# A change to a kernel

A Trainium2 kernel in raw Bass for eight cores. Each change is traced through the code before it is run; then its result is given, and at the end why.

## The inputs

From the reference program:

~~~python
D_MODEL = 1024
BATCH = 1
SEQ = 512
DEPTH = 1
CONV_GROUPS = 8
ATTN_HEADS = 8
HEAD_DIM = D_MODEL // (CONV_GROUPS + ATTN_HEADS)
CONV_WIDTH = CONV_GROUPS * HEAD_DIM
ATTN_WIDTH = ATTN_HEADS * HEAD_DIM
MIX_WIDTH = CONV_WIDTH + ATTN_WIDTH
IN_WIDTH = 3 * CONV_WIDTH + 3 * ATTN_WIDTH
CONV_K = 3
MOBA_BLOCK = 256
MOBA_TOPK = 3
ATTN_Q_CHUNK = 64
PEER_HEADS = 8
PEER_NKEYS = 128
PEER_N_EXPERTS = PEER_NKEYS * PEER_NKEYS
PEER_DKEY = 256
PEER_TOPK = 16
PEER_TOKEN_CHUNK = 128
NORM_EPS = 1e-6
NEG_INF = -1e30
kernel_name = "hybrid_conv_moba_peer_block"
_drawn_inputs = setup_inputs
def setup_inputs(seed: int = 0) -> dict:
    key = jax.random.key(seed)
    ks = jax.random.split(key, 16)
    D = D_MODEL
    def nrm(k, shape, scale):
        return jax.random.normal(k, shape, jnp.float32) * scale
    return {
        "x": nrm(ks[0], (BATCH, SEQ, D), 1.0),
        "c": nrm(ks[1], (BATCH, D), 1.0),
        "ada_w": nrm(ks[2], (DEPTH, D, 6 * D), 0.5 * D ** -0.5),
        "ada_b": nrm(ks[3], (DEPTH, 6 * D), 0.02),
        "mix_pre_gain": 1.0 + nrm(ks[4], (DEPTH, D), 0.02),
        "mix_post_gain": 1.0 + nrm(ks[5], (DEPTH, D), 0.02),
        "w_in": nrm(ks[6], (DEPTH, D, IN_WIDTH), D ** -0.5),
        "conv_w": nrm(ks[7], (DEPTH, CONV_K, CONV_WIDTH), CONV_K ** -0.5),
        "group_gain": 1.0 + nrm(ks[8], (DEPTH, MIX_WIDTH), 0.02),
        "w_out": nrm(ks[9], (DEPTH, MIX_WIDTH, D), MIX_WIDTH ** -0.5),
        "ffn_pre_gain": 1.0 + nrm(ks[10], (DEPTH, D), 0.02),
        "ffn_post_gain": 1.0 + nrm(ks[11], (DEPTH, D), 0.02),
        "peer_wq": nrm(ks[12], (DEPTH, D, PEER_HEADS * PEER_DKEY), D ** -0.5),
        "peer_keys": nrm(ks[13], (DEPTH, PEER_HEADS, 2, PEER_NKEYS, PEER_DKEY // 2), (PEER_DKEY // 2) ** -0.5),
        "peer_u": nrm(ks[14], (DEPTH, PEER_N_EXPERTS, D), D ** -0.5),
        "peer_v": nrm(ks[15], (DEPTH, PEER_N_EXPERTS, D), D ** -0.5),
    }
def setup_inputs(seed=0):
    import zlib
    import numpy as np
    out = dict(_drawn_inputs(seed))
    spreads = {}
    factors = {}
    for name, (base, spread) in spreads.items():
        noise = np.random.default_rng([zlib.crc32(name.encode()), seed]).standard_normal(out[name].shape)
        drawn = base * np.exp(spread * noise) if base else spread * noise
        out[name] = __import__('jax').numpy.asarray(drawn.astype(out[name].dtype))
    for name, factor in factors.items():
        out[name] = (out[name] * factor).astype(out[name].dtype)
    return out
~~~

## The kernel

This version passes the check below. Parts that the changes do not touch are left out, as marked.

~~~python
from contextlib import ExitStack
import numpy as np
import concourse.bass as bass
from concourse import mybir
from concourse.alu_op_type import AluOpType as ALU
ACT = mybir.ActivationFunctionType
F32 = mybir.dt.float32
F16 = mybir.dt.float16
BF16 = mybir.dt.bfloat16
U32 = mybir.dt.uint32
AX = mybir.AxisListType
CORES = 8
P = 128
D = 1024
T = 512
OWN = T // CORES
HALO = 2
KC = D // P
TT = T // P
BANK = 512
HD = 64
HEADS = 8
PAIRS = HEADS // 2
CONV = 512
HALF = D // 2
GROUPS = D // HD
PH = 8
PG = PH // 2
NK = 128
K16 = 16
EPS = 1e-6
NEG = -1e30
LOG_EXP_TABLES = 6
W_SCALE = 256.0
PG1, PG1P, PGG, PG2, PG2P, PB, PC, PL, NPAR = 0, 8, 16, 24, 32, 40, 88, 96, 97
SH1, SC1, GT1, SH2, SC2, GT2 = (8 * j for j in range(6))
SLOT = 2048
STREAM = ([("ada", SC1), ("ada", SH1), ("k", 0), ("v", 0), ("ada", SC1 + 2), ("ada", SH1 + 2),
           ("ada", SC1 + 4), ("ada", SH1 + 4), ("k", 1), ("v", 1), ("ada", SC1 + 6), ("ada", SH1 + 6)]
          + [("gb", 0), ("q", 0), ("gb", 1), ("q", 1)] + [("ada", GT1 + 2 * j) for j in range(4)]
          + [("gc", 0), ("gc", 1), ("hx", 0), ("hx", 1)] + [("ada", SC2 + 2 * j) for j in range(4)]
          + [("wout", j) for j in (0, 2, 1, 3)] + [("ada", SH2 + 2 * j) for j in range(4)]
          + [("wq", j) for j in (0, 4, 1, 5, 2, 6, 3, 7)] + [("ada", GT2 + 2 * j) for j in range(4)])
WIN_COL = {"gb": 0, "gc": 512, "hx": 1024, "q": 1536, "k": 2048, "v": 2560}
SLOT_AT = {s: n for n, s in enumerate(STREAM)}
RING = 12
ADA_SEEN = list(np.cumsum([2 * (kind == "ada") for kind, _ in STREAM]))
W_SEEN = list(np.cumsum([kind != "ada" for kind, _ in STREAM]))
ROWS = PG * 2 * K16
PQ_COLS = (slice(0, 2 * P), slice(2 * P, 4 * P), slice(4 * P, 8 * P))
PQ_HEADS = ((0,), (1,), (2, 3))
GRING = 2 * RING
class Chain:
    def __init__(self, eng, sem):
        self.eng, self.sem, self.n = eng, sem, 0
    def mark(self, ins):
        self.n += 1
        ins.then_inc(self.sem, 1)
        return self.n
    def settle(self, n=None):
        self.eng.wait_ge(self.sem, self.n if n is None else n)
    def link(self, ins):
        self.mark(ins)
        self.settle()
def build(nc, xT, par, conv_row, mask_row, keys, stream, u, v, out):
    with ExitStack() as ctx:
        def sb(name, shape, dt=F32):
            return ctx.enter_context(nc.sbuf_tensor(name, shape, dt))
        def sem(name):
            return ctx.enter_context(nc.semaphore(name))
        psum = ctx.enter_context(nc.psum_tensor("psum", [P, 8 * BANK], F32))
        def bank(b, n=1):
            return psum[:, BANK * b:BANK * (b + n)]
        ring = sb("ring", [P, RING, SLOT])
        hT = sb("hT", [P, KC, T])
        sq = sb("sq", [P, 2, T])
# ... lines 77 to 94 left out
        twins = sb("twins", [P, P])
# ... lines 96 to 102 left out
        conv_u = sb("conv_u", [P, 4, CONV])
# ... lines 104 to 121 left out
        top_v = sb("top_v", [P, 2, K16])
        top_i = sb("top_i", [P, 2, K16], U32)
        top_f = sb("top_f", [P, 2, K16])
        work = sb("work", [P, 2, NK])
        cand, cand2 = conv_w[:, 0, 0:256], conv_w[:, 0, 256:512]
        hot = conv_w[:, 1, 0:256].rearrange("p (h k a) -> p h k a", h=2, a=K16)
        best_v = sb("best_v", [P, PG, K16])
        best_p = sb("best_p", [P, K16], U32)
        rank = sb("rank", [P, 2, K16], U32)
        sel = sb("sel", [P, 2, K16])
        row_idx = sb("row_idx", [P, PG, K16], U32)
        neg_best = sb("neg_best", [P, PG])
        gate = sb("gate", [P, PG, K16])
        gate_sum = sb("gate_sum", [P, PG])
        dots = sb("dots", [P, PG, K16])
        gelu = sb("gelu", [P, PG, K16])
        w_row = sb("w_row", [P, PG, K16])
        w_diag = conv_u[:, :, :].rearrange("p a b -> p (a b)").rearrange("p (r k t) -> p r k t", r=2, k=K16)
        s_x = [sem(f"x_in{j}") for j in range(KC // 2)]
        s_par, s_conv_in, s_mask, s_keys = (sem(n) for n in ("params_in", "conv_taps_in", "mask_in", "keys_in"))
        s_slot = [sem(f"slot_in{j}") for j in range(RING)]
        s_const = sem("consts_ready")
        s_silu = sem("silu_ready")
        s_spread = sem("consts_spread")
        s_siluc = sem("silu_rows_ready")
        s_taps = sem("conv_taps_ready")
        s_own = sem("own_x_ready")
# ... lines 149 to 195 left out
        s_h2T = sem("h2T_ready")
        s_twin = sem("h2_twinned")
        s_qdone = sem("first_peer_q_done")
        s_pq = sem("peer_q_ready")
        s_pqtr = sem("peer_q_transposed")
        s_pqT = sem("peer_qT_ready")
        s_ps = sem("peer_scores_ready")
        s_idx = sem("row_indices_ready")
        s_gate = sem("gate_exp_ready")
        s_gath = [sem(f"row_in{j}") for j in range(GRING)]
        s_dot = sem("dot_ready")
        s_gelu = sem("gelu_ready")
        s_wd = sem("weights_ready")
        s_vacc = sem("v_row_added")
        s_fin = sem("out_ready")
        s_out = sem("out_stored")
        s_dve = sem("dve_chain")
        s_act = sem("act_chain")
        s_pool = sem("pool_chain")
        def landed(eng, kind, j):
            n = SLOT_AT[(kind, j)]
            eng.wait_ge(s_slot[n % RING], 16 * (n // RING + 1))
            return ring[:, n % RING, :]
        def low_part(w):
            return w[:, 0:SLOT // 2].bitcast(F16)
        def row_buffer(n):
            n %= GRING
            return ring[:, n // 2, D * (n % 2):D * (n % 2) + D]
        def row_in(eng, n):
            eng.wait_ge(s_gath[n % GRING], 16 * (n // GRING + 1))
            return row_buffer(n)
        def gather_number(g, which, k):
            return (2 * g + which) * K16 + k
        KEY_BANK, VALUE_BANK, ATT_BANK, PROB_BANK = (4, 5, 6, 7), (0, 1, 2, 3), (0, 1, 2, 3), (0, 1, 2, 3)
        SILU_BANK, TAP_BANK, OWN_BANK = 1, (3, 4, 5), 6
        STAT_BANK, GBQ_BANK, QT_BANK, GC_BANK, HX_BANK, CONV_BANK, PV_BANK = 0, 4, 5, 6, 7, 4, 5
        YT_BANK, MIX_BANK, SUM_BANK, ROW_BANK, H2T_BANK, TWIN_BANK = (6, 7), 4, 5, (0, 1, 2, 3), 6, 0
        PQ_BANK, PQT_BANK, SCORE_BANK, V_BANK, LAST_SUM_BANK = (4, 7, 3), (2, 6, 2), (5, 4, 7, 2), 6, 5
        block = ctx.enter_context(nc.Block())
        @block.sync
        def _(sp):
            for j in range(KC // 2):
                sp.dma_start(hT[:, 2 * j:2 * j + 2, :], xT[:, 2 * j:2 * j + 2, :]).then_inc(s_x[j], 16)
            for n, (kind, j) in enumerate(STREAM):
                if n >= RING:
                    if STREAM[n - RING][0] == "ada":
                        sp.wait_ge(s_ada, int(ADA_SEEN[n - RING]))
                    else:
                        sp.wait_ge(s_wused, int(W_SEEN[n - RING]))
                sp.dma_start(ring[:, n % RING, :], stream[n]).then_inc(s_slot[n % RING], 16)
                if (kind, j) == ("ada", GT1 + 6):
                    sp.dma_start(keys_sb[:, :, :], keys).then_inc(s_keys, 16)
            sp.wait_ge(s_fin, 1)
            sp.dma_start(out[:, 0:HALF // 2], tmp[:, 0:HALF // 2]).then_inc(s_out, 16)
            sp.wait_ge(s_out, 32)
        @block.gpsimd
        def _(pool):
            ch = Chain(pool, s_pool)
            ch.link(pool.memset(ones[:, :], 1.0))
            ch.link(pool.memset(eps_sb[:, :], EPS))
            ch.link(pool.memset(q_blk[:, :, :], 0.0))
            ch.link(pool.memset(ident[:, :], 0.0))
            ch.link(pool.affine_select(out=ident[:, :], in_=ident[:, :], compare_op=ALU.not_equal, fill=1.0,
                                       base=0, pattern=[[-1, P]], channel_multiplier=1))
            for a in range(2):
                ch.link(pool.tensor_tensor(out=twins[:, OWN * a:OWN * a + OWN], in0=ident[:, 0:OWN],
                                           in1=ident[:, OWN:P], op=ALU.add))
            ch.link(pool.tensor_copy(twins_bf[:, :], twins[:, :]))
            pool.iota(iota16[:, :], pattern=[[1, K16]], base=0, channel_multiplier=0,
                      allow_small_or_imprecise_dtypes=True).then_inc(s_const, 1)
            ch.link(pool.memset(ones_bf[:, :], 1.0))
            ch.link(pool.memset(later[:, :], 0.0))
            ch.link(pool.affine_select(out=later[:, :], in_=later[:, :], compare_op=ALU.is_ge, fill=NEG,
                                       base=0, pattern=[[-1, OWN]], channel_multiplier=1))
            pool.tensor_copy(later_bf[:, :], later[:, :]).then_inc(s_later, 1)
            for j in range(KC // 2):
                pool.wait_ge(s_x[j], 16)
            pool.wait_ge(s_rstd, 1)
            pool.wait_ge(s_spread, 3)
            for kc in range(KC):
                if kc == 2:
                    pool.wait_ge(s_vlo, 1)
                pool.tensor_tensor(out=hT[:, kc, :], in0=hT[:, kc, :], in1=rstd[:, :], op=ALU.mult
                                   ).then_inc(s_xr, 1)
            for n in range(ROWS):
                g, which, k = n // (2 * K16), n // K16 % 2, n % K16
                if which == 0 and k % 8 == 0:
                    pool.wait_ge(s_idx, 2 * g + k // 8 + 1)
                if n < GRING:
                    last = len(STREAM) - RING + n // 2
                    if STREAM[last][0] == "ada":
                        pool.wait_ge(s_ada, int(ADA_SEEN[last]))
                    else:
                        pool.wait_ge(s_wused, int(W_SEEN[last]))
                else:
                    m = n - GRING
                    pool.wait_ge(s_vacc if m // K16 % 2 else s_dot, m // (2 * K16) * K16 + m % K16 + 1)
                pool.indirect_dma_start(out=row_buffer(n), out_offset=None, in_=v if which else u,
                                        in_offset=bass.IndirectOffsetOnAxis(ap=row_idx[:, g, k:k + 1], axis=0)
                                        ).then_inc(s_gath[n % GRING], 16)
        @block.scalar
        def _(act):
            ch = Chain(act, s_act)
            tmp_sq = h2[:, :]
            def log_exp_tables():
                act.add_instruction(mybir.InstLoadActFuncSet(
                    name=nc.get_next_instruction_name(), engine=mybir.EngineType.Activation, ins=[], outs=[],
                    act_func_set_id=LOG_EXP_TABLES))
            def inverse_root(dst, src, width):
                ch.link(act.activation(dst, src, ACT.Ln, bias=eps_sb[0:dst.shape[0], :], scale=1.0 / width))
                return act.activation(dst, dst, ACT.Exp, scale=-0.5)
            act.dma_start(par_sb[:, :], par).then_inc(s_par, 16)
            act.dma_start(taps_row.rearrange("p t n -> p (t n)"), conv_row).then_inc(s_conv_in, 16)
            act.dma_start(mask_sb[:, :], mask_row).then_inc(s_mask, 16)
            act.wait_ge(s_par, 16)
            act.activation(silu_col[:, :], par_sb[:, PC:PC + KC], ACT.Silu).then_inc(s_silu, 1)
# ... lines 312 to 328 left out
            def modulate(kc):
                act.wait_ge(s_xr, kc + 1)
                act.wait_ge(s_hmod, kc // 2 + 1)
                if kc >= 2:
                    act.wait_ge(s_hlo, kc - 1)
                    act.wait_ge(s_hown, kc - 1)
                h32 = sq[:, kc % 2, :]
                act.activation(h32, hT[:, kc, :], ACT.Identity, bias=mod[:, SH1 + kc:SH1 + kc + 1],
                               scale=mod[:, SC1 + kc:SC1 + kc + 1]).then_inc(s_h32, 1)
                act.wait_ge(s_h32, kc + 1)
                act.activation(h_hi[:, kc, :], h32, ACT.Copy).then_inc(s_hhi, 1)
                act.activation(h_own[:, kc, :], h32[:, 0:OWN + HALO], ACT.Copy).then_inc(s_hown, 1)
            def weight_high(kind, half):
                act.activation(w_hi[kind][:, half, :], landed(act, kind, half), ACT.Copy, scale=W_SCALE
                               ).then_inc(s_whi, 1)
# ... lines 344 to 356 left out
            for j in range(TT):
                act.activation(kT[:, j, :], bank(KEY_BANK[j]), ACT.Copy, scale=1.0 / W_SCALE).then_inc(s_kT, 1)
            act.wait_ge(s_wused, 4)
            for j in range(TT):
                act.activation(v_tok[:, j, :], bank(VALUE_BANK[j]), ACT.Copy, scale=1.0 / W_SCALE).then_inc(s_v, 1)
            act.wait_ge(s_wused, 8)
            act.activation(gbq_sb[OWN:P, :], bank(GBQ_BANK)[OWN:P, :], ACT.Copy, scale=HD ** -0.5).then_inc(s_gbq, 1)
            act.activation(gbq_sb[0:OWN, :], bank(GBQ_BANK)[0:OWN, :], ACT.Copy).then_inc(s_gbq, 1)
            act.wait_ge(s_qtr, 1)
# ... lines 366 to 368 left out
            for hp in range(PAIRS):
                act.wait_ge(s_nmax, hp + 1)
                act.activation(probs[:, hp, :], bank(ATT_BANK[hp]), ACT.Exp, bias=negmax[:, hp:hp + 1],
                               accum_out=psums[:, hp:hp + 1]).then_inc(s_exp, 1)
            act.wait_ge(s_wused, 10)
            act.activation(gc_sb[0:OWN + HALO, :], bank(GC_BANK)[0:OWN + HALO, :], ACT.Copy).then_inc(s_gc, 1)
# ... lines 375 to 380 left out
            inverse_root(gsum[:, :], gsum[:, :], HD).then_inc(s_grstd, 1)
            def modulation_row(r):
                act.wait_ge(s_row, r + 1)
                act.activation(rows[:, r, :], bank(ROW_BANK[r]), ACT.Copy).then_inc(s_rowev, 1)
            def token_norm(r, src, sum_bank):
                act.activation(tmp_sq, src, ACT.Square, accum_out=norm[:, r:r + 1]).then_inc(s_half, 1)
                act.wait_ge(s_whole, r + 1)
                inverse_root(norm[:, r:r + 1], bank(sum_bank)[:, 0:1], D).then_inc(s_nrstd, 1)
# ... lines 389 to 393 left out
            token_norm(1, x_sb[:, :], SUM_BANK)
            modulation_row(2)
            act.wait_ge(s_h2tr, 1)
            act.activation(h2T[:, :, :, :].rearrange("p j a t -> p (j a t)"), bank(H2T_BANK), ACT.Copy
                           ).then_inc(s_h2T, 1)
            for j, cols in enumerate(PQ_COLS):
                n = cols.stop - cols.start
                if j == 0:
                    act.wait_ge(s_qdone, 1)
                else:
                    act.wait_ge(s_wused, 16 + 4 * j)
                act.activation(pq[:, cols], bank(PQ_BANK[j])[:, 0:n], ACT.Copy).then_inc(s_pq, 1)
                act.wait_ge(s_pqtr, j + 1)
                act.activation(pqT[:, cols], bank(PQT_BANK[j])[:, 0:n], ACT.Copy).then_inc(s_pqT, 1)
            for g in range(PG):
                act.wait_ge(s_idx, 2 * g + 2)
                act.activation(gate[:, g, :], best_v[:, g, :], ACT.Exp, bias=neg_best[:, g:g + 1],
                               accum_out=gate_sum[:, g:g + 1]).then_inc(s_gate, 1)
                if g == 0:
                    modulation_row(3)
                act.wait_ge(s_dot, (g + 1) * K16)
                act.activation(gelu[:, g, :], dots[:, g, :], ACT.Gelu_apprx_tanh).then_inc(s_gelu, 1)
            log_exp_tables()
            act.wait_ge(s_vacc, PG * K16)
            token_norm(2, bank(V_BANK), LAST_SUM_BANK)
            act.wait_ge(s_fin, 2)
            act.dma_start(out[:, HALF // 2:HALF], tmp[:, HALF // 2:HALF]).then_inc(s_out, 16)
        @block.vector
        def _(dve):
            ch = Chain(dve, s_dve)
            def ada_slot(first, silu=silu_c[:, :]):
                w = landed(dve, "ada", first)
                for j in range(2):
                    col = first + j
                    dve.tensor_tensor_reduce(out=w[:, D * j:D * j + D], in0=w[:, D * j:D * j + D],
                                             in1=silu, scale=1.0, scalar=0.0, op0=ALU.mult, op1=ALU.add,
                                             accum_out=mod[:, col:col + 1]).then_inc(s_ada, 1)
            def add_bias(col, n=8):
                dve.wait_ge(s_ada, int(ADA_SEEN[SLOT_AT[("ada", col + n - 2)]]))
                return dve.tensor_tensor(mod[:, col:col + n], mod[:, col:col + n], par_sb[:, PB + col:PB + col + n],
                                         ALU.add)
            def scale_of(col, gain, n=8):
                return dve.scalar_tensor_tensor(out=mod[:, col:col + n], in0=mod[:, col:col + n], scalar=1.0,
                                                in1=par_sb[:, gain:gain + n], op0=ALU.add, op1=ALU.mult)
            def gate_of(col, gain):
                return dve.tensor_tensor(mod[:, col:col + 8], mod[:, col:col + 8], par_sb[:, gain:gain + 8], ALU.mult)
# ... lines 440 to 446 left out
            def low_of_h(kc):
                dve.wait_ge(s_hhi, kc + 1)
                dve.tensor_tensor(h_lo[:, kc, :], sq[:, kc % 2, :], h_hi[:, kc, :], ALU.subtract).then_inc(s_hlo, 1)
            def weight_low(kind, half, done):
                w = landed(dve, kind, half)
                dve.wait_ge(s_whi, 2 * half + (1 if kind == "k" else 2))
                dve.scalar_tensor_tensor(out=low_part(w), in0=w, scalar=W_SCALE, in1=w_hi[kind][:, half, :],
                                         op0=ALU.mult, op1=ALU.subtract).then_inc(done, 1)
            dve.wait_ge(s_par, 16)
            dve.wait_ge(s_spread, 1)
# ... lines 457 to 505 left out
            def transposed(a):
                dve.wait_ge(s_ytr, a + 1)
                half = slice(KC // 2 * a, KC // 2 * a + KC // 2)
                dve.tensor_tensor(yT[:, half, :], bank(YT_BANK[a])[:, 0:PAIRS * OWN].rearrange("p (k t) -> p k t", t=OWN),
                                  par_sb[:, PGG:PGG + KC][:, half].unsqueeze(2).to_broadcast([P, KC // 2, OWN]),
                                  ALU.mult).then_inc(s_yT, 1)
            dve.wait_ge(s_conv, 1)
            dve.wait_ge(s_gbq, 2)
# ... lines 514 to 531 left out
            dve.scalar_tensor_tensor(out=x_sb[:, :], in0=tmp[:, :], scalar=norm[:, 0:1], in1=x_sb[:, :],
                                     op0=ALU.mult, op1=ALU.add).then_inc(s_x1, 1)
            ada_slot(SH2 + 6)
            add_bias(SH2).then_inc(s_mod, 1)
# ... lines 536 to 540 left out
            dve.scalar_tensor_tensor(out=h2[:, :], in0=tmp[:, :], scalar=norm[:, 1:2], in1=rows[:, 2, :],
                                     op0=ALU.mult, op1=ALU.add).then_inc(s_h2, 1)
            def top8(units, r):
                part = slice(8 * r, 8 * r + 8)
                def step(put, seen=None):
                    marks = []
                    for n, (vals, idx, src, left) in enumerate(units):
                        if seen is not None:
                            ch.settle(seen[n])
                        marks.append(ch.mark(put(vals, idx, left if r else src, src, left)))
                    return marks
# ... lines 552 to 557 left out
                ch.settle()
            def choose(g):
                dve.wait_ge(s_ps, g + 1)
                src = bank(SCORE_BANK[g])[:, 0:2 * NK]
                for r in range(2):
                    top8([(top_v[:, p, :], top_i[:, p, :], src[:, NK * p:NK * p + NK], work[:, p, :])
                          for p in range(2)], r)
                dve.tensor_copy(top_f[:, :, :], top_i[:, :, :])
                ch.link(dve.tensor_tensor(cand.rearrange("p (a b) -> p a b", a=K16),
                                          top_v[:, 0, :].unsqueeze(2).to_broadcast([P, K16, K16]),
                                          top_v[:, 1, :].unsqueeze(1).to_broadcast([P, K16, K16]), ALU.add))
                for r in range(2):
                    part = slice(8 * r, 8 * r + 8)
                    top8([(best_v[:, g, :], best_p[:, :], cand, cand2)], r)
                    if r == 0:
                        dve.tensor_scalar(neg_best[:, g:g + 1], best_v[:, g, 0:1], -1.0, None, ALU.mult)
                    dve.tensor_scalar(rank[:, 0, part], best_p[:, part], 4, None, ALU.logical_shift_right)
                    ch.link(dve.tensor_scalar(rank[:, 1, part], best_p[:, part], 15, None, ALU.bitwise_and))
                    ch.link(dve.tensor_tensor(hot, rank[:, :, part].unsqueeze(3).to_broadcast([P, 2, 8, K16]),
                                              iota16[:, :].unsqueeze(1).unsqueeze(1).to_broadcast([P, 2, 8, K16]),
                                              ALU.is_equal))
                    ch.link(dve.tensor_tensor(hot, hot, top_f[:, :, :].unsqueeze(2).to_broadcast([P, 2, 8, K16]),
                                              ALU.mult))
                    ch.link(dve.tensor_reduce(sel[:, :, part], hot, AX.X, ALU.add))
                    dve.scalar_tensor_tensor(out=row_idx[:, g, part], in0=sel[:, 0, part], scalar=float(NK),
                                             in1=sel[:, 1, part], op0=ALU.mult, op1=ALU.add).then_inc(s_idx, 1)
            def multiply(g):
                dve.wait_ge(s_twin, 2)
                for k in range(K16):
                    w = row_in(dve, gather_number(g, 0, k))
                    dve.tensor_tensor_reduce(out=w, in0=w, in1=bank(TWIN_BANK, 2), scale=1.0, scalar=0.0, op0=ALU.mult,
                                             op1=ALU.add, accum_out=dots[:, g, k:k + 1]).then_inc(s_dot, 1)
                dve.wait_ge(s_gate, g + 1)
                ch.link(dve.reciprocal(gate_sum[:, g:g + 1], gate_sum[:, g:g + 1]))
                dve.wait_ge(s_gelu, g + 1)
                ch.link(dve.scalar_tensor_tensor(out=w_row[:, g, :], in0=gelu[:, g, :], scalar=gate_sum[:, g:g + 1],
                                                 in1=gate[:, g, :], op0=ALU.mult, op1=ALU.mult))
                if g >= 2:
                    dve.wait_ge(s_vacc, (g - 1) * K16)
                dve.tensor_tensor(w_diag[:, g % 2, :, :], twins[:, 0:OWN].unsqueeze(1).to_broadcast([P, K16, OWN]),
                                  w_row[:, g, :].unsqueeze(2).to_broadcast([P, K16, OWN]), ALU.mult
                                  ).then_inc(s_wd, 1)
            choose(0)
            for j in range(4):
                ada_slot(GT2 + 2 * j)
            ch.link(add_bias(GT2))
            gate_of(GT2, PG2P).then_inc(s_mod, 1)
            choose(1)
            multiply(0)
            choose(2)
            multiply(1)
            choose(3)
            multiply(2)
            multiply(3)
            dve.wait_ge(s_rowev, 4)
            dve.wait_ge(s_half, 3)
            ch.link(dve.tensor_tensor(tmp[:, :], bank(V_BANK), rows[:, 3, :], ALU.mult))
            dve.wait_ge(s_nrstd, 3)
            for a in range(2):
                part = slice(HALF // 2 * a, HALF // 2 * a + HALF // 2)
                dve.scalar_tensor_tensor(out=tmp[:, part], in0=tmp[:, part], scalar=norm[:, 2:3], in1=x_sb[:, part],
                                         op0=ALU.mult, op1=ALU.add).then_inc(s_fin, 1)
        @block.tensor
        def _(pe):
            def project(kind, dst, lhs, kcs=range(KC)):
                for kc in kcs:
                    half, k = kc // 4, kc % 4
                    w = landed(pe, kind, half)
                    ins = pe.matmul(dst, lhs(kc), w[:, BANK * k:BANK * k + BANK], start=(kc == 0), stop=(kc == KC - 1))
                    if k == 3:
                        ins.then_inc(s_wused, 1)
            def project_half(first, second, half, dst, lhs, ks=range(4)):
                w = [landed(pe, kind, j) for kind, j in (first, second)]
                for k in ks:
                    kc = 4 * half + k
                    for a in range(2):
                        ins = pe.matmul(dst[OWN * a:OWN * a + OWN, :], lhs(kc), w[a][:, BANK * k:BANK * k + BANK],
                                        start=(kc == 0), stop=(kc == KC - 1))
                        if k == 3:
                            ins.then_inc(s_wused, 1)
            def spread_row(r, col):
                for j in range(KC // 2):
                    for a in range(2):
                        c = col + KC // 2 * a + j
                        ins = pe.matmul(bank(ROW_BANK[r])[OWN * a:OWN * a + OWN, P * j:P * j + P],
                                        mod[:, c:c + 1].to_broadcast([P, OWN]), ident[:, :], start=True, stop=True)
                ins.then_inc(s_row, 1)
            def add_halves(r, sum_bank):
                pe.wait_ge(s_half, r + 1)
                pe.matmul(bank(sum_bank)[:, 0:1], twins[:, :], norm[:, r:r + 1], start=True, stop=True
                          ).then_inc(s_whole, 1)
# ... lines 649 to 677 left out
                def keys_part(w, h, start=False, stop=False):
                    for j in range(TT):
                        ins = pe.matmul(bank(KEY_BANK[j]), w[:, BANK * k + P * j:BANK * k + P * j + P], h[:, kc, :],
                                        start=start, stop=stop)
                    return ins
                def values_part(h, w, start=False, stop=False):
                    for j in range(TT):
                        ins = pe.matmul(bank(VALUE_BANK[j]), h[:, kc, P * j:P * j + P],
                                        w[:, BANK * k:BANK * k + BANK], start=start, stop=stop)
                    return ins
# ... lines 688 to 706 left out
            def gc(kcs):
                project("gc", bank(GC_BANK)[0:OWN + HALO, :], lambda kc: h_own[:, kc, :], kcs)
# ... lines 709 to 736 left out
            def transpose_heads(a):
                part = slice(OWN * a, OWN * a + OWN)
                for j in range(KC // 2):
                    ins = pe.transpose(bank(YT_BANK[a])[:, OWN * j:OWN * j + OWN], y[part, P * j:P * j + P],
                                       ident[part, part])
                ins.then_inc(s_ytr, 1)
            def mix(half):
                pe.wait_ge(s_yT, half + 1)
                project_half(("wout", half), ("wout", 2 + half), half, bank(MIX_BANK), lambda kc: yT[:, kc, :])
# ... lines 746 to 769 left out
            def twin_rows(a):
                part = slice(OWN * a, OWN * a + OWN)
                pe.matmul(bank(TWIN_BANK + a), twins[part, :], h2[part, :], start=True, stop=True).then_inc(s_twin, 1)
            def expert_queries(part):
                cols = PQ_COLS[part]
                n, pair, at = cols.stop - cols.start, cols.start // BANK, cols.start % BANK
# ... lines 776 to 783 left out
                if at + n < BANK:
                    ins.then_inc(s_qdone, 1)
            def transpose_queries(part):
                cols = PQ_COLS[part]
                pe.wait_ge(s_pq, part + 1)
                for at in range(cols.start, cols.stop, P):
                    ins = pe.transpose(bank(PQT_BANK[part])[:, at - cols.start:at - cols.start + P], pq[:, at:at + P],
                                       ident[:, :])
                ins.then_inc(s_pqtr, 1)
            def expert_scores(part):
                pe.wait_ge(s_pqT, part + 1)
                for g in PQ_HEADS[part]:
                    for p in range(2):
                        for hh in range(2):
                            at = P * (2 * g + p) + OWN * hh
                            ins = pe.matmul(bank(SCORE_BANK[g])[OWN * hh:OWN * hh + OWN, NK * p:NK * p + NK],
                                            pqT[:, at:at + OWN], keys_sb[:, 2 * (PG * hh + g) + p, :],
                                            start=True, stop=True)
                    ins.then_inc(s_ps, 1)
# ... lines 803 to 809 left out
            expert_scores(0)
            expert_queries(1)
            transpose_queries(1)
            expert_scores(1)
            expert_queries(2)
            transpose_queries(2)
            expert_scores(2)
            pe.wait_ge(s_mod, 4)
            spread_row(3, GT2)
            for g in range(PG):
                pe.wait_ge(s_wd, g + 1)
                for k in range(K16):
                    w = row_in(pe, gather_number(g, 1, k))
                    for a in range(2):
                        ins = pe.matmul(bank(V_BANK)[OWN * a:OWN * a + OWN, :], w_diag[:, g % 2, k, :],
                                        w[:, BANK * a:BANK * a + BANK], start=(g == 0 and k == 0),
                                        stop=(g == PG - 1 and k == K16 - 1))
                    ins.then_inc(s_vacc, 1)
            add_halves(2, LAST_SUM_BANK)
def slots(w, cols):
    w = w[:, cols:cols + 512].reshape(2, 4, P, 512)
    return w.transpose(0, 2, 1, 3).reshape(2, P, SLOT)
def columns(vec):
    return vec.reshape(-1, P).T
def kernel(**inputs):
    import concourse.bacc as bacc
    from concourse.bass_utils import run_bass_kernel_spmd as run
    i = {k: np.asarray(a) for k, a in inputs.items()}
    ada = i["ada_w"][0].T.reshape(48, P, D)
    stream = np.empty((len(STREAM), P, SLOT), np.float32)
    for n, (kind, j) in enumerate(STREAM):
        if kind == "ada":
            stream[n] = ada[j:j + 2].transpose(1, 0, 2).reshape(P, SLOT)
        else:
            w, col = ((i["w_out"][0], 512 * (j // 2)) if kind == "wout" else
                      (i["peer_wq"][0], 512 * (j // 2)) if kind == "wq" else (i["w_in"][0], WIN_COL[kind]))
            stream[n] = slots(w, col)[j % 2]
    x = i["x"][0]
    par = np.concatenate([columns(i[n][0]) for n in (
        "mix_pre_gain", "mix_post_gain", "group_gain", "ffn_pre_gain", "ffn_post_gain", "ada_b")]
        + [columns(i["c"])], axis=1)
    shared = {
        "conv_row": np.ascontiguousarray(i["conv_w"][0].reshape(1, 3 * CONV)),
        "keys": np.ascontiguousarray(i["peer_keys"][0].reshape(2 * PH, NK, P).transpose(2, 0, 1)),
        "stream": stream,
        "u": np.ascontiguousarray(i["peer_u"][0]),
        "v": np.ascontiguousarray(i["peer_v"][0]),
    }
    maps = []
    for core in range(CORES):
        order = (OWN * core - HALO + np.arange(T)) % T
        own = OWN * core + np.arange(OWN)
        mask_row = np.where(order > own[-1], NEG, 0.0).astype(np.float32).reshape(1, T)
        there = np.ones((P, 1), np.float32)
        there[0:HALO, 0] = order[0:HALO] < OWN * core
        maps.append({
            "xT": np.ascontiguousarray(x[order].T.reshape(KC, P, T).transpose(1, 0, 2)),
            "par": np.concatenate([par, there], axis=1),
            "conv_row": shared["conv_row"],
            "mask_row": mask_row,
            **{n: shared[n] for n in ("keys", "stream", "u", "v")},
        })
    nc = bacc.Bacc("TRN2", target_bir_lowering=False, num_devices=1)
    args = [nc.dram_tensor(name, a.shape, mybir.dt.from_np(a.dtype), kind="ExternalInput").ap()
            for name, a in maps[0].items()]
    out = nc.dram_tensor("out", (P, HALF), F32, kind="ExternalOutput").ap()
    build(nc, *args, out)
    r = run(nc, maps, core_ids=list(range(CORES)))
    halves = np.stack([r.results[core]["out"] for core in range(CORES)]).reshape(CORES, 2, OWN, HALF)
    return np.ascontiguousarray(halves.transpose(0, 2, 1, 3)).reshape(1, T, D)
~~~

## The check

Each version is built for the chip and then run in the instruction-level simulator with its race detector on. The run must end, and the outputs must be finite and agree with the reference within bounds. A version can fail by a data race, a semaphore race, a deadlock, NaN or inf, wrong values, a read of memory that it has not written, or a refusal by the build. The simulator fills memory that was never written with NaN and refuses most reads of bytes that still belong to an earlier tile.

## Change 1, to the kernel above

~~~diff
--- before.py
+++ after.py
@@ -46,10 +46,12 @@
 RING = 12
 ADA_SEEN = list(np.cumsum([2 * (kind == "ada") for kind, _ in STREAM]))
 W_SEEN = list(np.cumsum([kind != "ada" for kind, _ in STREAM]))
-ROWS = PG * 2 * K16
+BLOCKS = PG * K16
+BATCH = 4
+BATCHES = BLOCKS // BATCH
+SPLIT = BLOCKS - BATCH
 PQ_COLS = (slice(0, 2 * P), slice(2 * P, 4 * P), slice(4 * P, 8 * P))
 PQ_HEADS = ((0,), (1,), (2, 3))
-GRING = 2 * RING
 class Chain:
     def __init__(self, eng, sem):
         self.eng, self.sem, self.n = eng, sem, 0
@@ -62,7 +64,7 @@
     def link(self, ins):
         self.mark(ins)
         self.settle()
-def build(nc, xT, par, conv_row, mask_row, keys, stream, u, v, out):
+def build(nc, xT, par, conv_row, mask_row, keys, stream, uv, out):
     with ExitStack() as ctx:
         def sb(name, shape, dt=F32):
             return ctx.enter_context(nc.sbuf_tensor(name, shape, dt))
@@ -136,7 +138,10 @@
         dots = sb("dots", [P, PG, K16])
         gelu = sb("gelu", [P, PG, K16])
         w_row = sb("w_row", [P, PG, K16])
-        w_diag = conv_u[:, :, :].rearrange("p a b -> p (a b)").rearrange("p (r k t) -> p r k t", r=2, k=K16)
+        w_diag = conv_u[:, 0, :].rearrange("p (r k t) -> p r k t", r=2, k=BATCH)
+        half_f = sb("half_f", [P, BATCH])
+        half_idx = sb("half_idx", [P, 2, BATCH], U32)
+        uv_half = uv.rearrange("e (r d) -> (e r) d", r=2)
         s_x = [sem(f"x_in{j}") for j in range(KC // 2)]
         s_par, s_conv_in, s_mask, s_keys = (sem(n) for n in ("params_in", "conv_taps_in", "mask_in", "keys_in"))
         s_slot = [sem(f"slot_in{j}") for j in range(RING)]
@@ -202,7 +207,9 @@
         s_ps = sem("peer_scores_ready")
         s_idx = sem("row_indices_ready")
         s_gate = sem("gate_exp_ready")
-        s_gath = [sem(f"row_in{j}") for j in range(GRING)]
+        s_gath = [sem(f"block_in{j}") for j in range(RING)]
+        s_vrow = [sem(f"last_v_in{j}") for j in range(BATCH)]
+        s_hidx = sem("half_row_indices_ready")
         s_dot = sem("dot_ready")
         s_gelu = sem("gelu_ready")
         s_wd = sem("weights_ready")
@@ -218,21 +225,24 @@
             return ring[:, n % RING, :]
         def low_part(w):
             return w[:, 0:SLOT // 2].bitcast(F16)
-        def row_buffer(n):
-            n %= GRING
-            return ring[:, n // 2, D * (n % 2):D * (n % 2) + D]
-        def row_in(eng, n):
-            eng.wait_ge(s_gath[n % GRING], 16 * (n // GRING + 1))
-            return row_buffer(n)
-        def gather_number(g, which, k):
-            return (2 * g + which) * K16 + k
+        def block(n):
+            return ring[:, n % RING, :]
+        def u_rows(eng, n):
+            eng.wait_ge(s_gath[n % RING], 16 * (n // RING + 1))
+            return block(n)[:, 0:D]
+        def v_rows(eng, n):
+            if n >= SPLIT:
+                eng.wait_ge(s_vrow[n - SPLIT], 16)
+            else:
+                eng.wait_ge(s_gath[n % RING], 16 * (n // RING + 1))
+            return block(n)[:, D:2 * D]
         KEY_BANK, VALUE_BANK, ATT_BANK, PROB_BANK = (4, 5, 6, 7), (0, 1, 2, 3), (0, 1, 2, 3), (0, 1, 2, 3)
         SILU_BANK, TAP_BANK, OWN_BANK = 1, (3, 4, 5), 6
         STAT_BANK, GBQ_BANK, QT_BANK, GC_BANK, HX_BANK, CONV_BANK, PV_BANK = 0, 4, 5, 6, 7, 4, 5
         YT_BANK, MIX_BANK, SUM_BANK, ROW_BANK, H2T_BANK, TWIN_BANK = (6, 7), 4, 5, (0, 1, 2, 3), 6, 0
         PQ_BANK, PQT_BANK, SCORE_BANK, V_BANK, LAST_SUM_BANK = (4, 7, 3), (2, 6, 2), (5, 4, 7, 2), 6, 5
-        block = ctx.enter_context(nc.Block())
-        @block.sync
+        program = ctx.enter_context(nc.Block())
+        @program.sync
         def _(sp):
             for j in range(KC // 2):
                 sp.dma_start(hT[:, 2 * j:2 * j + 2, :], xT[:, 2 * j:2 * j + 2, :]).then_inc(s_x[j], 16)
@@ -248,7 +258,7 @@
             sp.wait_ge(s_fin, 1)
             sp.dma_start(out[:, 0:HALF // 2], tmp[:, 0:HALF // 2]).then_inc(s_out, 16)
             sp.wait_ge(s_out, 32)
-        @block.gpsimd
+        @program.gpsimd
         def _(pool):
             ch = Chain(pool, s_pool)
             ch.link(pool.memset(ones[:, :], 1.0))
@@ -277,23 +287,35 @@
                     pool.wait_ge(s_vlo, 1)
                 pool.tensor_tensor(out=hT[:, kc, :], in0=hT[:, kc, :], in1=rstd[:, :], op=ALU.mult
                                    ).then_inc(s_xr, 1)
-            for n in range(ROWS):
-                g, which, k = n // (2 * K16), n // K16 % 2, n % K16
-                if which == 0 and k % 8 == 0:
+            for n in range(BLOCKS):
+                g, k = n // K16, n % K16
+                if k % 8 == 0:
                     pool.wait_ge(s_idx, 2 * g + k // 8 + 1)
-                if n < GRING:
-                    last = len(STREAM) - RING + n // 2
+                if n < RING:
+                    last = len(STREAM) - RING + n
                     if STREAM[last][0] == "ada":
                         pool.wait_ge(s_ada, int(ADA_SEEN[last]))
                     else:
                         pool.wait_ge(s_wused, int(W_SEEN[last]))
                 else:
-                    m = n - GRING
-                    pool.wait_ge(s_vacc if m // K16 % 2 else s_dot, m // (2 * K16) * K16 + m % K16 + 1)
-                pool.indirect_dma_start(out=row_buffer(n), out_offset=None, in_=v if which else u,
-                                        in_offset=bass.IndirectOffsetOnAxis(ap=row_idx[:, g, k:k + 1], axis=0)
-                                        ).then_inc(s_gath[n % GRING], 16)
-        @block.scalar
+                    pool.wait_ge(s_vacc, n - RING + 1)
+                if n < SPLIT:
+                    pool.indirect_dma_start(out=block(n), out_offset=None, in_=uv,
+                                            in_offset=bass.IndirectOffsetOnAxis(ap=row_idx[:, g, k:k + 1], axis=0)
+                                            ).then_inc(s_gath[n % RING], 16)
+                else:
+                    if n == SPLIT:
+                        pool.wait_ge(s_hidx, 1)
+                    pool.indirect_dma_start(
+                        out=block(n)[:, 0:D], out_offset=None, in_=uv_half,
+                        in_offset=bass.IndirectOffsetOnAxis(ap=half_idx[:, 0, n - SPLIT:n - SPLIT + 1], axis=0)
+                    ).then_inc(s_gath[n % RING], 16)
+            for j in range(BATCH):
+                pool.indirect_dma_start(
+                    out=block(SPLIT + j)[:, D:2 * D], out_offset=None, in_=uv_half,
+                    in_offset=bass.IndirectOffsetOnAxis(ap=half_idx[:, 1, j:j + 1], axis=0)
+                ).then_inc(s_vrow[j], 16)
+        @program.scalar
         def _(act):
             ch = Chain(act, s_act)
             tmp_sq = h2[:, :]
@@ -405,20 +427,26 @@
                 act.activation(pq[:, cols], bank(PQ_BANK[j])[:, 0:n], ACT.Copy).then_inc(s_pq, 1)
                 act.wait_ge(s_pqtr, j + 1)
                 act.activation(pqT[:, cols], bank(PQT_BANK[j])[:, 0:n], ACT.Copy).then_inc(s_pqT, 1)
-            for g in range(PG):
+            def gate_exp(g):
                 act.wait_ge(s_idx, 2 * g + 2)
                 act.activation(gate[:, g, :], best_v[:, g, :], ACT.Exp, bias=neg_best[:, g:g + 1],
                                accum_out=gate_sum[:, g:g + 1]).then_inc(s_gate, 1)
-                if g == 0:
-                    modulation_row(3)
-                act.wait_ge(s_dot, (g + 1) * K16)
-                act.activation(gelu[:, g, :], dots[:, g, :], ACT.Gelu_apprx_tanh).then_inc(s_gelu, 1)
+            gate_exp(0)
+            modulation_row(3)
+            gate_exp(1)
+            for b in range(BATCHES):
+                g, k = b * BATCH // K16, b * BATCH % K16
+                if k == 0 and 1 <= g < PG - 1:
+                    gate_exp(g + 1)
+                act.wait_ge(s_dot, (b + 1) * BATCH)
+                act.activation(gelu[:, g, k:k + BATCH], dots[:, g, k:k + BATCH], ACT.Gelu_apprx_tanh
+                               ).then_inc(s_gelu, 1)
             log_exp_tables()
-            act.wait_ge(s_vacc, PG * K16)
+            act.wait_ge(s_vacc, BLOCKS)
             token_norm(2, bank(V_BANK), LAST_SUM_BANK)
             act.wait_ge(s_fin, 2)
             act.dma_start(out[:, HALF // 2:HALF], tmp[:, HALF // 2:HALF]).then_inc(s_out, 16)
-        @block.vector
+        @program.vector
         def _(dve):
             ch = Chain(dve, s_dve)
             def ada_slot(first, silu=silu_c[:, :]):
@@ -581,34 +609,50 @@
                     ch.link(dve.tensor_reduce(sel[:, :, part], hot, AX.X, ALU.add))
                     dve.scalar_tensor_tensor(out=row_idx[:, g, part], in0=sel[:, 0, part], scalar=float(NK),
                                              in1=sel[:, 1, part], op0=ALU.mult, op1=ALU.add).then_inc(s_idx, 1)
-            def multiply(g):
-                dve.wait_ge(s_twin, 2)
-                for k in range(K16):
-                    w = row_in(dve, gather_number(g, 0, k))
-                    dve.tensor_tensor_reduce(out=w, in0=w, in1=bank(TWIN_BANK, 2), scale=1.0, scalar=0.0, op0=ALU.mult,
-                                             op1=ALU.add, accum_out=dots[:, g, k:k + 1]).then_inc(s_dot, 1)
+            def split_last_rows():
+                ch.link(dve.tensor_copy(half_f[:, :], row_idx[:, PG - 1, K16 - BATCH:K16]))
+                dve.tensor_scalar(half_idx[:, 0, :], half_f[:, :], 2.0, None, ALU.mult)
+                dve.tensor_scalar(half_idx[:, 1, :], half_f[:, :], 2.0, 1.0, ALU.mult, ALU.add).then_inc(s_hidx, 1)
+            def gates(g):
                 dve.wait_ge(s_gate, g + 1)
                 ch.link(dve.reciprocal(gate_sum[:, g:g + 1], gate_sum[:, g:g + 1]))
-                dve.wait_ge(s_gelu, g + 1)
-                ch.link(dve.scalar_tensor_tensor(out=w_row[:, g, :], in0=gelu[:, g, :], scalar=gate_sum[:, g:g + 1],
-                                                 in1=gate[:, g, :], op0=ALU.mult, op1=ALU.mult))
-                if g >= 2:
-                    dve.wait_ge(s_vacc, (g - 1) * K16)
-                dve.tensor_tensor(w_diag[:, g % 2, :, :], twins[:, 0:OWN].unsqueeze(1).to_broadcast([P, K16, OWN]),
-                                  w_row[:, g, :].unsqueeze(2).to_broadcast([P, K16, OWN]), ALU.mult
+                ch.link(dve.tensor_scalar(gate[:, g, :], gate[:, g, :], gate_sum[:, g:g + 1], None, ALU.mult))
+            def dot_batch(b):
+                dve.wait_ge(s_twin, 2)
+                for n in range(BATCH * b, BATCH * b + BATCH):
+                    w = u_rows(dve, n)
+                    dve.tensor_tensor_reduce(out=w, in0=w, in1=bank(TWIN_BANK, 2), scale=1.0, scalar=0.0, op0=ALU.mult,
+                                             op1=ALU.add, accum_out=dots[:, n // K16, n % K16:n % K16 + 1]
+                                             ).then_inc(s_dot, 1)
+            def weigh_batch(b):
+                g, k = b * BATCH // K16, b * BATCH % K16
+                part = slice(k, k + BATCH)
+                dve.wait_ge(s_gelu, b + 1)
+                ch.link(dve.tensor_tensor(w_row[:, g, part], gelu[:, g, part], gate[:, g, part], ALU.mult))
+                if b >= 2:
+                    dve.wait_ge(s_vacc, (b - 1) * BATCH)
+                dve.tensor_tensor(w_diag[:, b % 2, :, :], twins[:, 0:OWN].unsqueeze(1).to_broadcast([P, BATCH, OWN]),
+                                  w_row[:, g, part].unsqueeze(2).to_broadcast([P, BATCH, OWN]), ALU.mult
                                   ).then_inc(s_wd, 1)
             choose(0)
             for j in range(4):
                 ada_slot(GT2 + 2 * j)
             ch.link(add_bias(GT2))
             gate_of(GT2, PG2P).then_inc(s_mod, 1)
-            choose(1)
-            multiply(0)
-            choose(2)
-            multiply(1)
-            choose(3)
-            multiply(2)
-            multiply(3)
+            gates(0)
+            for b in range(BATCHES):
+                if b * BATCH % K16 == 0:
+                    g = b * BATCH // K16
+                    if g + 1 < PG:
+                        choose(g + 1)
+                    if g + 1 == PG - 1:
+                        split_last_rows()
+                    if g:
+                        gates(g)
+                dot_batch(b)
+                if b:
+                    weigh_batch(b - 1)
+            weigh_batch(BATCHES - 1)
             dve.wait_ge(s_rowev, 4)
             dve.wait_ge(s_half, 3)
             ch.link(dve.tensor_tensor(tmp[:, :], bank(V_BANK), rows[:, 3, :], ALU.mult))
@@ -617,7 +661,7 @@
                 part = slice(HALF // 2 * a, HALF // 2 * a + HALF // 2)
                 dve.scalar_tensor_tensor(out=tmp[:, part], in0=tmp[:, part], scalar=norm[:, 2:3], in1=x_sb[:, part],
                                          op0=ALU.mult, op1=ALU.add).then_inc(s_fin, 1)
-        @block.tensor
+        @program.tensor
         def _(pe):
             def project(kind, dst, lhs, kcs=range(KC)):
                 for kc in kcs:
@@ -816,15 +860,14 @@
             expert_scores(2)
             pe.wait_ge(s_mod, 4)
             spread_row(3, GT2)
-            for g in range(PG):
-                pe.wait_ge(s_wd, g + 1)
-                for k in range(K16):
-                    w = row_in(pe, gather_number(g, 1, k))
-                    for a in range(2):
-                        ins = pe.matmul(bank(V_BANK)[OWN * a:OWN * a + OWN, :], w_diag[:, g % 2, k, :],
-                                        w[:, BANK * a:BANK * a + BANK], start=(g == 0 and k == 0),
-                                        stop=(g == PG - 1 and k == K16 - 1))
-                    ins.then_inc(s_vacc, 1)
+            for n in range(BLOCKS):
+                if n % BATCH == 0:
+                    pe.wait_ge(s_wd, n // BATCH + 1)
+                w = v_rows(pe, n)
+                for a in range(2):
+                    ins = pe.matmul(bank(V_BANK)[OWN * a:OWN * a + OWN, :], w_diag[:, n // BATCH % 2, n % BATCH, :],
+                                    w[:, BANK * a:BANK * a + BANK], start=(n == 0), stop=(n == BLOCKS - 1))
+                ins.then_inc(s_vacc, 1)
             add_halves(2, LAST_SUM_BANK)
 def slots(w, cols):
     w = w[:, cols:cols + 512].reshape(2, 4, P, 512)
@@ -852,8 +895,7 @@
         "conv_row": np.ascontiguousarray(i["conv_w"][0].reshape(1, 3 * CONV)),
         "keys": np.ascontiguousarray(i["peer_keys"][0].reshape(2 * PH, NK, P).transpose(2, 0, 1)),
         "stream": stream,
-        "u": np.ascontiguousarray(i["peer_u"][0]),
-        "v": np.ascontiguousarray(i["peer_v"][0]),
+        "uv": np.concatenate([i["peer_u"][0], i["peer_v"][0]], axis=1),
     }
     maps = []
     for core in range(CORES):
@@ -867,7 +909,7 @@
             "par": np.concatenate([par, there], axis=1),
             "conv_row": shared["conv_row"],
             "mask_row": mask_row,
-            **{n: shared[n] for n in ("keys", "stream", "u", "v")},
+            **{n: shared[n] for n in ("keys", "stream", "uv")},
         })
     nc = bacc.Bacc("TRN2", target_bir_lowering=False, num_devices=1)
     args = [nc.dram_tensor(name, a.shape, mybir.dt.from_np(a.dtype), kind="ExternalInput").ap()
~~~

### Trace

1. Hunks in order.
- Constants: `ROWS` and `GRING` go; `BLOCKS`=64, `BATCH`=4, `BATCHES`=16, `SPLIT`=60 come.
- `build` takes `uv` in place of `u` and `v`.
- `w_diag` becomes a view of `conv_u[:, 0, :]`; new `half_f` [128,4], `half_idx` [128,2,4] U32, DRAM view `uv_half`.
- Semaphores: 24 row semaphores become 12 `s_gath`, 4 `s_vrow` and `s_hidx`.
- Helpers `block`, `u_rows`, `v_rows` replace the row helpers; the Block object is renamed `program`.
- Pool: 60 whole-row gathers, 4 u-half gathers, 4 v-half gathers.
- Scalar: `gate_exp` separated, gelu per batch of 4.
- Vector: `split_last_rows`, `gates`, `dot_batch`, `weigh_batch` and a new main loop.
- Tensor: the V loop goes over 64 blocks.
- Host: `u` and `v` concatenated into `uv`.

2. Shapes. `conv_u[:, 0, :]` has 512 elements; 2·4·64 = 512, so the rearrange fits. A `uv` row has 2048 floats, equal to `SLOT`, so `block(n)` takes one row per partition. `uv_half` turns each row into two of 1024: index 2r is u and 2r+1 is v. The largest index is 2·16383+1 = 32767, exact in fp32. Growth is 48 bytes a partition, less than a space question. Semaphore count falls from 24 to 17 here.

3. Host argument order: `maps[0]` ends with keys, stream, uv, which matches `build(nc, xT, par, conv_row, mask_row, keys, stream, uv, out)`. All five decorators are printed as `@program.…`, so the local function `block` does not hide the Block object from them.

4. Ring handover from stream to gathers. `STREAM` has 12+4+4+4+4+4+4+8+4 = 48 entries, so `last` = 36+n and 36 % 12 = 0: block n takes exactly the slot of stream entry 36+n. Blocks 0..7 wait on `s_wused` for wq slots, blocks 8..11 on `s_ada` for GT2 slots. Those GT2 slots are consumed after `choose(0)` and before any dot, so the pool is released.

5. Ring reuse. Block 12 waits `s_vacc` ≥ 1, that is block 0's matmuls done; block 35 waits 24; block 63 waits 52. Could the u half still be in use by the vector engine? Block m's matmul needs `s_wd` m//4+1, which follows `s_gelu`, which follows `s_dot` for that batch, so the in-place `tensor_tensor_reduce` has completed. The final v-half gathers into slots 0..3 come after the pool's wait for 52, which covers blocks 48..51. That overwrite is ordered.

6. Gather counts. For slot 0, blocks 0,12,24,36,48 give 16..80, and block 60's u half gives 96; `u_rows(60)` waits 16·6 = 96. `v_rows(60)` waits `s_vrow[0]` ≥ 16, its only increment. Block 59 (slot 11) waits 80 with 5 gathers. Each slot has one gather in flight, since the next waits for the previous consumer; no increment of another gather can meet these waits.

7. Deadlock? `dot_batch(b)` needs block 4b+3, which needs `s_vacc` 4b−8, the end of batch b−3. `weigh_batch(b-3)` was issued in trip b−2, so it precedes. For b=15: vacc 52, batch 12, weighed in trip 13. The scalar side: `gate_exp(1)` needs `s_idx` 4, given by `choose(1)` in trip 0 before the first dot. `gate_exp(2)` at scalar b=4 needs `s_idx` 6, from `choose(2)` in trip 4 before `dot_batch(4)`. `gates(2)` in trip 8 needs `s_gate` 3, issued at scalar b=4; `gates(3)` in trip 12 needs 4, issued at scalar b=8. `s_hidx` is raised in trip 8, well before block 60 matters. No cycle appears.

8. `w_diag` slots: `weigh_batch(2)` waits `s_vacc` ≥ 4, batch 0 finished; `weigh_batch(15)` waits 56, batch 13 finished, same parity. Closed. The product within is protected by `ch.link` on `w_row`. In `gates`, reciprocal and multiply are each linked, and `s_gate` orders the scalar writes.

9. PSUM: the V loop keeps `V_BANK` 6 with `start=(n == 0)` for each 64-partition half; those lie in different quadrants, so one half's clear leaves the other's bits alone, as the Trainium skill's PSUM page gives the zero region. `TWIN_BANK` 0 and 1 are still read after `s_twin` 2.

10. `split_last_rows`, called in trip 8 directly after `choose(3)`. Its first line is `ch.link(dve.tensor_copy(half_f[:, :], row_idx[:, PG - 1, K16 - BATCH:K16]))`, reading `row_idx[:, 3, 12:16]`. Who writes those bytes? The last instruction of `choose(3)` in its r=1 trip: `dve.scalar_tensor_tensor(out=row_idx[:, g, part], …).then_inc(s_idx, 1)` with `part` = 8..15. The two are neighbours on the vector queue.

11. Does something order them? The write increments `s_idx` (to 8), not `s_dve`, and is not passed through `ch.mark`. The last vector wait before it is the settle after the `tensor_reduce` into `sel`, which covers nothing later. `split_last_rows` begins with no `dve.wait_ge(s_idx, 8)`; the `link` around the copy settles only after the copy itself. So no wait stands between producer and consumer.

12. Could queue order close it? The Trainium skill's VectorE page says the per-instruction drain does not make a same-engine read-after-write safe, and reports a `tensor_copy` seeing the stale tail of what the preceding instruction wrote. Its held rule lets a start be delayed only by a change of starting quadrant; both operands here start at partition 0, so nothing printed delays the copy. Before the change `row_idx` was read only by the pool, after its `s_idx` wait. Other dependent vector pairs printed in `choose` have a settle between them, for example `hot` and `sel`. The hole is real.

13. The rest of the function: `half_f` is linked before both `tensor_scalar` reads, and the first `half_idx` write precedes the one raising `s_hidx` on the same FIFO engine, which the pool waits for. `expert_queries` and `top8` bodies are partly left out; `choose` reaches `row_idx` only through printed lines, so the finding does not rest on them.

14. Weighing. Ring reuse, counts, waits and shapes all close; the one fault is the unordered read of `row_idx[:, 3, 12:16]` after its write. It lies on every schedule, since no semaphore links the pair, and the detector is expected to report it at the copy, before stale indices could become wrong values. The forecast is a data race.

Verdict before the run: it fails with a data race (chance of passing: 4 in 100).

### Result

The version failed with a data race.

~~~text
RaceCondition: Single-core race (core 0)
READ(row_idx) without proper synchronization with prior op WRITE(row_idx) which is DVE instruction #363, but this READ is only synchronized with DVE instructions through #362.
Prior Instruction I-1252 : DVE TensorScalarPtr wait:S[dve_chain]>=123 out=[dt.uint32@row_idx_set+56:[[64, 128], [1, 8]]] in=[dt.float32@sel_set+8:[[32, 128], [1, 8]], 128, dt.float32@sel_set+24:[[32, 128], [1, 8]]] op0=AluOpType.mult reverse0=False op1=AluOpType.add reverse1=False apply_transpose=False is_tensor_scalar_addr=False is_scalar_tensor_tensor=True is_tensor_tensor_scan=False negate_second_output=False  update:S[row_indices_ready]++1
Current Instruction I-1253 : DVE TensorCopy out=[dt.float32@half_f_set:[[4, 128], [1, 4]]] in=[dt.uint32@row_idx_set+60:[[64, 128], [1, 4]]]  update:S[dve_chain]++1
~~~

## Trying a fix

Steps 10 and 11 found this fault. DVE instruction #363, I-1252, writes row_idx and updates row_indices_ready. I-1253 copies row_idx to half_f, synchronized only through #362. The repair must make the vector engine wait for all eight increments of s_idx before the copy.

~~~diff
--- before.py
+++ after.py
@@ -611,4 +611,5 @@
                                              in1=sel[:, 1, part], op0=ALU.mult, op1=ALU.add).then_inc(s_idx, 1)
             def split_last_rows():
+                dve.wait_ge(s_idx, 2 * PG)
                 ch.link(dve.tensor_copy(half_f[:, :], row_idx[:, PG - 1, K16 - BATCH:K16]))
                 dve.tensor_scalar(half_idx[:, 0, :], half_f[:, :], 2.0, None, ALU.mult)
~~~

Four calls of choose raise s_idx twice each, so 2 * PG = 8 is reached exactly by the write that the copy reads. That write is already queued ahead of the wait, so no deadlock arises and no count changes. The remaining risk is a second fault behind the first, in the half-row gathers or the reuse of ring slots; their printed waits and counts close, so a pass is likely. Chance of passing: 91 in 100.

The patched version passed the check.

The pass confirms that the added wait orders the copy after the write; the patched version was not run on a chip. The patch cures the fault and gives up no part of the change. The wait for 8 asks for no more than that write's completion. The printed lines show no other place to mend, and the half-row gathers and ring reuse passed the same check.

## Why change 1 failed

The rule that decides the case stands on the Trainium skill's VectorE page: neither queue order nor the drain makes a read directly after a write on the same engine safe, and a semaphore wait between the two does. Before the change the printed reader of `row_idx` was Pool, behind `pool.wait_ge(s_idx, ...)`. On a chip the copy could read stale values, which would become wrong half-row indices.

The trace in hindsight. The forecast was right by the true cause. Steps 10 to 12 decided it, and they hold on the missing wait and on queue order.

Step 12 is too narrow in "only by a change of starting quadrant": the page's `hold_next` also holds an instruction that follows one whose pointer scalar starts in another quadrant than an input from the same memory. The write's scalar is the immediate `float(NK)`, so the conclusion stands.

Step 6 is false in "Each slot has one gather in flight" for slots 0 to 3 at the end: Pool issues the v halves of blocks 60 to 63 without waiting for their u halves to land. The two halves raise different semaphores, `s_gath` and `s_vrow`, and fill different columns, so the waits of that step still hold.

The other counts hold on recount: 48 stream entries, 48 bytes, waits of 24, 52, 56, 80 and 96. The patched version's pass agrees with the closings on ring reuse, deadlock and `w_diag`. The trace named no second fault, and the run showed none.

To carry over. When a change adds a vector instruction that reads what an earlier vector instruction wrote for another engine, check that a vector wait or an explicit drain stands between the two, the wait on a count that shows that write complete, such as one raised by that write or by a later vector instruction; a link placed after the read does not order it.
